# A change to a kernel

A Trainium2 kernel in Tile. Each change is traced through the code before it is run; then its result is given, and at the end why.

## The inputs

From the reference program:

~~~python
D_MODEL = 1024
BATCH = 1
SEQ = 256
DEPTH = 2
BRANCH_WIDTH = D_MODEL // 2
N_BRANCHES = 4
ATT_HEADS = 8
ATT_KV_HEADS = 2
ATT_HEAD_DIM = BRANCH_WIDTH // ATT_HEADS
ROT_DIM = ATT_HEAD_DIM // 4
ROPE_THETA = 500000.0
IDX_HEADS = 4
IDX_HEAD_DIM = 64
INDEX_TOPK = 256
Q_BLOCK = 128
RWKV_HEAD = 64
RWKV_HEADS = BRANCH_WIDTH // RWKV_HEAD
RWKV_DECAY_LORA = 32
RWKV_A_LORA = 32
RWKV_GATE_LORA = 96
RWKV_GN_EPS = 64e-5
POOL_WINDOWS = (2, 4, 8, 16)
POOL_GROUPS = len(POOL_WINDOWS)
POOL_GROUP_DIM = BRANCH_WIDTH // POOL_GROUPS
RET_HEADS = 8
RET_KEY_DIM = BRANCH_WIDTH // 2 // RET_HEADS
RET_VALUE_DIM = BRANCH_WIDTH // RET_HEADS
RET_CHUNK = 128
RET_THETA = 10000.0
RET_GN_EPS = 1e-6
D_FF = 4 * D_MODEL
NORM_EPS = 1e-5
A_COLS = (ATT_HEADS * ATT_HEAD_DIM, ATT_KV_HEADS * ATT_HEAD_DIM, ATT_KV_HEADS * ATT_HEAD_DIM,
          IDX_HEADS * IDX_HEAD_DIM, IDX_HEAD_DIM, IDX_HEADS)
C_COLS = (BRANCH_WIDTH,)
N_A = sum(A_COLS)
N_B = sum(B_COLS)
N_C = sum(C_COLS)
def setup_inputs(seed=0):
    out = dict(first_inputs(seed))
    for name, value in second_inputs(seed + 1).items():
        if name != "x":
            out[name + "_2"] = value
    return out
def setup_inputs(seed=0):
    import zlib
    import numpy as np
    out = dict(_drawn_inputs(seed))
    spreads = {}
    factors = {'rwkv_w2': 2.946,
     'rwkv_a0': 2.865,
     'rwkv_k_k': 2.706,
     'norm_mix_2': 6.007,
     'norm_ffn_2': 4.68,
     'gdn_a_log_2': 3.624,
     'gdn_o_norm_2': 8.0,
     'mla_q_norm_2': 8.0,
     'mla_kv_norm_2': 8.0,
     'final_norm_2': 2.958}
    for name, (base, spread) in spreads.items():
        noise = np.random.default_rng([zlib.crc32(name.encode()), seed]).standard_normal(out[name].shape)
        drawn = base * np.exp(spread * noise) if base else spread * noise
        out[name] = jnp.asarray(drawn.astype(out[name].dtype))
    for name, factor in factors.items():
        out[name] = (out[name] * factor).astype(out[name].dtype)
    return out
~~~

## The kernel

This version passes the check below. Parts that the changes do not touch are left out, as marked.

~~~python
import math
from contextlib import ExitStack
import numpy as np
import concourse.bacc as _bacc
import concourse.bass as bass
import concourse.tile as tile
from concourse import mybir
from concourse.bass_utils import run_bass_kernel_spmd
import concourse._compat as _compat
def _quiet(*args, **kwargs):
    pass
_compat.warn_once_per_call_stack = _quiet
_compat.log.warn_once_per_call_stack = _quiet
try:
    bass.log.warn_once_per_call_stack = _quiet
except Exception:
    pass
F = mybir.dt.float32
R = mybir.dt.float32r
I32 = mybir.dt.int32
U32 = mybir.dt.uint32
U8 = mybir.dt.uint8
AF = mybir.ActivationFunctionType
OP = mybir.AluOpType
AX = mybir.AxisListType
PSUM = bass.MemoryType.PSUM
P = 128
S = 256
D = 1024
W = 512
KAPPA = math.exp(-0.5)
MAGIC = 12582912.0
NEG = -1e30
def chunks_f(w):
    k, n = w.shape
    return w.reshape(k // P, P, n // P, P).transpose(2, 1, 0, 3)
def chunks_t(w):
    k, n = w.shape
    return w.reshape(2, 4, P, n // 256, 256).transpose(3, 0, 2, 1, 4).reshape(-1, P, 4, 256)
def chunks_r(w):
    k, n = w.shape
    return w.reshape(k // P, P, n)
def cols(v):
    return v.reshape(-1, P).T
def inv_freqs():
    f = np.float32
    a = f(500000.0) ** (-np.arange(0, 16, 2, dtype=f) / f(16))
    r = f(1.0) / (f(10000.0) ** np.linspace(0.0, 1.0, 16, dtype=f))
    b = f(10000.0) ** (-np.arange(0, 128, 2, dtype=f) / f(128))
    c = f(10000.0) ** (-np.arange(0, 64, 2, dtype=f) / f(64))
    return [x.astype(f) for x in (a, r, b, c)]
def constants():
# ... lines 53 to 78 left out
    freq = np.tile(np.concatenate(inv_freqs())[None, :], (P, 1))
    iota = np.tile(p[None, :], (P, 1))
# ... lines 81 to 86 left out
    for j in range(7):
        b = 1 << j
        bt, bs = p[:, None] // b, p[None, :] // b
        lev.append((bt % 2 == 1) & (bs == bt - 1))
    masks = np.concatenate([m4.reshape(P, -1), np.stack(lev, 1).reshape(P, -1)], 1).astype(np.float32)
    def flat(d):
        offs, arrs, o = {}, [], 0
        for k, v in d.items():
            v = v.reshape(P, -1)
            offs[k] = (o, v.shape[1])
            o += v.shape[1]
            arrs.append(v)
        return offs, np.ascontiguousarray(np.concatenate(arrs, 1).astype(np.float32))
    return flat(parts), flat(late), masks
(COFF, CARR), (LOFF, LARR), MARR = constants()
MERGE = (2, 3, 0, 1)
def _lay(names):
    o, out = 0, {}
    for n, w in names:
        out[n] = (o, w)
        o += w
    out["_n"] = o
    return out
PV1 = _lay([("an", 8), ("mu", 12), ("mu1", 1), ("mu2", 1), ("w0", 4), ("a0", 4), ("kk", 4), ("ka", 4), ("rk", 4),
            ("lng", 4), ("lnb", 4), ("ps", 4), ("gn", 4), ("gb", 32), ("mn", 8)])
PV2 = _lay([("nm", 8), ("nf", 8), ("mb", 48), ("gd", 2), ("cv", 48), ("on", 1), ("qn", 4), ("kn", 2)])
def pack(a):
    f = np.ascontiguousarray
    o = {}
    L = 2
# ... lines 117 to 131 left out
    for l in range(L):
# ... lines 133 to 136 left out
        mu2[:32, 0] = m(ad0, 32)
        pvs.append(np.concatenate([
            cols(a["attn_norm_g"][l]), cols(m(r0, 512)), cols(m(k0, 512)), cols(m(v0, 512)), mu1, mu2,
            cols(a["rwkv_w0"][l]), cols(a["rwkv_a0"][l]), cols(a["rwkv_k_k"][l]), cols(a["rwkv_k_a"][l]),
            cols(a["rwkv_r_k"][l]), cols(a["rwkv_ln_g"][l]), cols(a["rwkv_ln_b"][l]), cols(a["pool_scale"][l]),
            cols(a["ret_gn_g"][l]), cols(a["gate_b"][l].reshape(-1)), cols(a["mlp_norm_g"][l])], 1))
        sm = np.zeros((P, 1536), np.float32)
# ... lines 144 to 146 left out
        sm[:, 1024:] = a["pool_w"][l].transpose(1, 0, 2).reshape(P, 512)
        sms.append(sm)
    o["pv1"] = f(np.stack(pvs))
    o["sm1"] = f(np.stack(sms))
# ... lines 151 to 185 left out
    o["fin2"] = f(a["final_norm_2"].reshape(1, D))
    pv = []
    for l in range(L):
        d = {"nm": cols(a["norm_mix_2"][l]), "nf": cols(a["norm_ffn_2"][l]), "mb": cols(a["mod_b_2"][l])}
# ... lines 190 to 196 left out
        d["kn"] = cols(a["mla_kv_norm_2"][0])
        pv.append(np.concatenate([d[k] for k in PV2 if k != "_n"], 1))
    o["pv2"] = f(np.stack(pv))
    return o
class K:
    def __init__(s, ctx, tc, I, O, upto):
        s.ctx, s.tc, s.nc, s.I, s.O, s.upto = ctx, tc, tc.nc, I, O, upto
        s.n = 0
        s.dbg = {}
        s.xs_alloc = s.nt_alloc = None
    def pool(s, name, bufs=1, space=None, ctx=None):
        kw = dict(space=space) if space is not None else {}
        return (ctx or s.ctx).enter_context(s.tc.tile_pool(name=name, bufs=bufs, **kw))
    def t(s, pool, shape, dt=F, tag="t", bufs=None):
        s.n += 1
        kw = dict(bufs=bufs) if bufs is not None else {}
        return pool.tile(shape, dt, tag=tag, name=f"{tag}_{s.n}", **kw)
    def mm(s, shape=(P, 512)):
        return s.t(s.pmm, list(shape), F, "mm")
    def sm(s, shape=(P, 512)):
        return s.t(s.psm, list(shape), F, "sm")
    def load_w(s, src, shape):
        nc = s.nc
        n = 1
        for k in shape:
            n *= k
        raw = s.t(s.ring, [P, 1024], F, "raw", bufs=s.RAW)[:, :n]
        hi = s.t(s.ring, [P, 1024], R, "hi", bufs=s.HI)[:, :n]
        lo = s.t(s.ring, [P, 1024], R, "lo", bufs=s.HI)[:, :n]
        nc.sync.dma_start(raw, src)
        nc.scalar.copy(hi, raw)
        nc.vector.tensor_tensor(lo, raw, hi.bitcast(F), op=OP.subtract)
        v = lambda x: x.rearrange("p (a b) -> p a b", b=shape[-1]) if len(shape) == 2 else \
            x.rearrange("p (a b c) -> p a b c", b=shape[1], c=shape[2])
        return v(hi), v(lo)
    def mm3(s, out, lh, ll, rh, rl, start, stop):
        m = s.nc.tensor.matmul
        m(out, lh, rh, start=start, stop=False)
        m(out, lh, rl, start=False, stop=False)
        m(out, ll, rh, start=False, stop=stop)
    def split(s, hi, lo, src, eng=None):
        s.nc.scalar.copy(hi, src)
        s.nc.vector.tensor_tensor(lo, src, hi.bitcast(F), op=OP.subtract)
    def rsqrt(s, out, v, n, tmp):
        nc = s.nc
        nc.scalar.activation(out, v, AF.Ln)
        nc.scalar.activation(out, out, AF.Exp, scale=-0.5)
        nc.vector.tensor_tensor(tmp, out, out, op=OP.mult)
        nc.vector.tensor_tensor(tmp, tmp, v, op=OP.mult)
        nc.vector.tensor_scalar(tmp, tmp, -0.5, 1.5, op0=OP.mult, op1=OP.add)
        nc.vector.tensor_tensor(out, out, tmp, op=OP.mult)
    def setup(s):
        nc, I = s.nc, s.I
        s.RAW, s.HI = 4, 3
        s.pst = s.pool("pst")
        s.ring = s.pool("ring")
        s.pmm = s.pool("pmm", 4, PSUM)
        s.psm = s.pool("psm", 4, PSUM)
        s.x = s.t(s.pst, [P, 2, D], F, "x")
        nc.sync.dma_start(s.x, I["x"].rearrange("(t p) d -> p t d", p=P))
        cst = s.t(s.pst, [P, CARR.shape[1]], F, "cst")
        nc.sync.dma_start(cst, I["cst"])
        s.msk = s.t(s.pst, [P, MARR.shape[1]], U8, "msk")
        for i in range(2):
            mf = s.t(s.ring, [P, 1024], F, "raw", bufs=s.RAW)[:, :704]
            nc.sync.dma_start(mf, I["msk"][:, i * 704:(i + 1) * 704])
            nc.vector.tensor_copy(s.msk[:, i * 704:(i + 1) * 704], mf)
        s.c = {k: cst[:, o:o + n] for k, (o, n) in COFF.items()}
        s.ident = s.c["ident"]
        s.sel8 = s.c["sel8"].rearrange("p (b h) -> p b h", b=4)
        s.selg = s.c["selg"].rearrange("p (b h) -> p b h", b=8)
        s.selt8 = s.c["selt8"].rearrange("p (b h) -> p b h", b=4)
        s.mask4 = s.msk[:, :512]
        s.mlev = s.msk[:, 512:].rearrange("p (l c) -> p l c", l=7)
        s.ones = s.t(s.pst, [P, 1], F, "ones")
        nc.vector.memset(s.ones, 1.0)
        s.eps = {}
        for i, v in enumerate((1e-5, 1e-6, 64e-5)):
            s.eps[v] = s.t(s.pst, [P, 1], F, f"eps{i}")
            nc.vector.memset(s.eps[v], v)
        nf = COFF["freq"][1]
        pos = s.t(s.pst, [P, 2, 2], I32, "pos")
        nc.sync.dma_start(pos, I["pos"])
        posf = s.t(s.pst, [P, 2, 2], F, "posf")
        nc.vector.tensor_copy(posf, pos)
        s.cos = s.t(s.pst, [P, 2, nf], F, "cos")
        s.sin = s.t(s.pst, [P, 2, nf], F, "sin")
        with s.tc.tile_pool(name="rope", bufs=1) as rp:
            ang = s.t(rp, [P, 2, nf], F, "ang")
            q = s.t(rp, [P, 2, nf], F, "q")
            for t in range(2):
                nc.vector.tensor_scalar(ang[:, t, :24], s.c["freq"][:, :24], posf[:, 0, t:t + 1], None, op0=OP.mult)
                nc.vector.tensor_scalar(ang[:, t, 24:], s.c["freq"][:, 24:], posf[:, 1, t:t + 1], None, op0=OP.mult)
            c1 = 6.28125
            c2 = float(np.float32(2 * math.pi - c1) // np.float32(2.0 ** -22) * 2.0 ** -22)
            c2 = round((2 * math.pi - c1) * 2 ** 17) / 2.0 ** 17
            c3 = 2 * math.pi - c1 - c2
            nc.vector.tensor_scalar(q, ang, 1.0 / (2 * math.pi), MAGIC, op0=OP.mult, op1=OP.add)
            nc.vector.tensor_scalar(q, q, MAGIC, None, op0=OP.subtract)
            for c in (c1, c2, c3):
                nc.vector.scalar_tensor_tensor(ang, q, -c, ang, op0=OP.mult, op1=OP.add)
            lim = 3.1415925
            nc.vector.tensor_scalar(q, ang, lim, -lim, op0=OP.min, op1=OP.max)
            nc.scalar.activation(s.sin, q, AF.Sin)
            nc.vector.tensor_scalar(ang, ang, math.pi / 2, None, op0=OP.add)
            nc.vector.tensor_scalar(q, ang, math.pi, -2 * math.pi, op0=OP.is_gt, op1=OP.mult)
            nc.vector.tensor_tensor(ang, ang, q, op=OP.add)
            nc.vector.tensor_scalar(q, ang, lim, -lim, op0=OP.min, op1=OP.max)
            nc.scalar.activation(s.cos, q, AF.Sin)
    def rstd(s, pool, x, eps):
        nc = s.nc
        ss = s.t(pool, [P, 2], F, "ss", bufs=2)
        tmp = s.t(pool, [P, 2], F, "rt", bufs=2)
        out = s.t(pool, [P, 2], F, "rs", bufs=2)
        for t in range(2):
            junk = s.xs_alloc() if s.xs_alloc else s.t(pool, [P, D], F, "o4", bufs=s.O4)
            nc.scalar.activation(junk, x[:, t, :], AF.Square, accum_out=ss[:, t:t + 1])
        nc.vector.tensor_scalar(ss, ss, 1.0 / D, eps, op0=OP.mult, op1=OP.add)
        s.rsqrt(out, ss, 2, tmp)
        return out
    def norm_T(s, pool, eps, scale, bias=None):
        nc = s.nc
        rs = s.rstd(pool, s.x, eps)
        hi = s.t(s.pst, [P, 8, S], R, "hT", bufs=1)
        lo = s.t(s.pst, [P, 8, S], R, "lT", bufs=1)
        xs = []
        for t in range(2):
            y = s.xs_alloc() if s.xs_alloc else s.t(pool, [P, D], F, "o4", bufs=s.O4)
            nc.vector.tensor_scalar(y, s.x[:, t, :], rs[:, t:t + 1], None, op0=OP.mult)
            xs.append(y)
        for k2 in range(4):
            ps = s.mm((P, 2, S))
            for j in range(2):
                for t in range(2):
                    k = 2 * k2 + j
                    nc.tensor.transpose(ps[:, j, t * P:(t + 1) * P], xs[t][:, k * P:(k + 1) * P], s.ident)
            for j in range(2):
                k = 2 * k2 + j
                if bias is None:
                    nc.scalar.activation(hi[:, k, :], ps[:, j, :], AF.Copy, scale=scale[:, k:k + 1])
                    nc.vector.scalar_tensor_tensor(lo[:, k, :], ps[:, j, :], scale[:, k:k + 1],
                                                   hi[:, k, :].bitcast(F), op0=OP.mult, op1=OP.subtract)
                else:
                    y = s.nt_alloc() if s.nt_alloc else s.t(pool, [P, S], F, "nt", bufs=2)
                    nc.vector.tensor_scalar(y, ps[:, j, :], scale[:, k:k + 1], bias[:, k:k + 1],
                                            op0=OP.mult, op1=OP.add)
                    s.split(hi[:, k, :], lo[:, k, :], y)
        return hi, lo
    def proj_f(s, out, w, h):
        for k in range(8):
            s.mm3(out, w[0][:, k, :], w[1][:, k, :], h[0][:, k, :], h[1][:, k, :], k == 0, k == 7)
    def proj_t(s, out, w, h, t):
        for k in range(8):
            a, b = w[k // 4]
            sl = slice(t * P, (t + 1) * P)
            s.mm3(out, h[0][:, k, sl], h[1][:, k, sl], a[:, k % 4, :], b[:, k % 4, :], k == 0, k == 7)
    def block1(s):
        nc, I = s.nc, s.I
        with ExitStack() as ctx:
            s.b1 = s.pool("b1", ctx=ctx)
            late = s.t(s.b1, [P, LARR.shape[1]], F, "late")
            nc.sync.dma_start(late, I["cst1"])
            s.l = {k: late[:, o:o + n] for k, (o, n) in LOFF.items()}
            for l in range(2):
                s.layer1(l)
                if s.upto == f"b1l{l}":
                    return
            s.final(s.b1, "fin1", 1e-5)
    def final(s, pool, name, eps):
        nc = s.nc
        fw = s.t(pool, [P, D], F, "o4", bufs=s.O4)
        src = s.I[name]
        nc.sync.dma_start(fw, bass.AP(tensor=src.tensor, offset=src.offset, ap=[[0, P], [1, D]]))
        rs = s.rstd(pool, s.x, eps)
        for t in range(2):
            nc.vector.scalar_tensor_tensor(s.x[:, t, :], s.x[:, t, :], rs[:, t:t + 1], fw, op0=OP.mult, op1=OP.mult)
    def pvs(s, l):
        pv = s.t(s.b1, [P, PV1["_n"]], F, "pv", bufs=2)
        s.nc.sync.dma_start(pv, s.I["pv1"][l])
        return {k: pv[:, v[0]:v[0] + v[1]] for k, v in PV1.items() if k != "_n"}
    def weave(s, *gens):
        live = [[g, w, 0.0] for g, w in gens]
        while live:
            live.sort(key=lambda e: e[2])
            e = live[0]
            try:
                next(e[0])
                e[2] += e[1]
            except StopIteration:
                live.remove(e)
    def layer1(s, l):
        nc, I, b1 = s.nc, s.I, s.b1
        v = s.pvs(l)
        sm = s.t(b1, [P, 1536], F, "smw", bufs=1)
        nc.sync.dma_start(sm, I["sm1"][l])
        s.h = s.norm_T(b1, 1e-5, v["an"])
        s.wf, s.wt = I["wf"][l], I["wt"][l]
        s.lora(v, sm)
        s.mg = s.t(b1, [P, 8, S], F, "mg", bufs=1)
        o_b = s.o_pair()
        s.weave((s.rwkv(v, sm, o_b), s.SHARE[0]), (s.others(l, v, sm), s.SHARE[1]))
        for _ in s.merge(l, v, 3, o_b):
            pass
        items = []
        for i in range(2):
            mh = s.t(b1, [P, 4, S], R, "o4", bufs=s.O4)
            ml = s.t(b1, [P, 4, S], R, "o4", bufs=s.O4)
            for k in range(0, 4, 2):
                s.split(mh[:, k:k + 2, :], ml[:, k:k + 2, :], s.mg[:, 4 * i + k:4 * i + k + 2, :])
            items += [(mh[:, k, :], ml[:, k, :], I["wo"][l][4 * i + k]) for k in range(4)]
        s.rows_out(items)
        s.mlp(l, v)
    SHARE = (1.0, 4.0)
    def others(s, l, v, sm):
        for n, f in enumerate((lambda o: s.poolb(v, sm, o), lambda o: s.ret(v, o), s.dsa)):
            o = s.o_pair()
            yield from f(o)
            yield from s.merge(l, v, n, o)
    def f_chunk(s, i):
        return s.load_w(s.wf[i].rearrange("p a b -> p (a b)"), (8, P))
    def f_pair(s, i):
        ps = s.mm((P, 2, S))
        for j in range(2):
            s.proj_f(ps[:, j, :], s.f_chunk(i + j), s.h)
        return ps
    def t_cols(s, i):
        w = [s.load_w(s.wt[2 * i + j].rearrange("p a b -> p (a b)"), (4, 256)) for j in range(2)]
        out = []
        for t in range(2):
            ps = s.mm((P, 256))
            s.proj_t(ps, w, s.h, t)
            out.append(ps)
        return out
    def acc4(s):
        return [[s.sm() for n in range(2)] for t in range(2)]
    def rows_step(s, acc, ah, al, w, start, stop):
        for t in range(2):
            for n in range(2):
                s.mm3(acc[t][n], ah[:, t * P:(t + 1) * P], al[:, t * P:(t + 1) * P],
                      w[0][:, n * 512:(n + 1) * 512], w[1][:, n * 512:(n + 1) * 512], start, stop)
    def add_acc(s, acc, g=None, pool=None):
        nc = s.nc
        for t in range(2):
            for n in range(2):
                xs = s.x[:, t, n * 512:(n + 1) * 512]
                if g is None:
                    nc.vector.tensor_tensor(xs, xs, acc[t][n], op=OP.add)
                else:
                    y = s.t(pool, [P, 512], F, "o2", bufs=s.O2)
                    nc.vector.tensor_tensor(y, acc[t][n], g[:, n * 512:(n + 1) * 512], op=OP.mult)
                    nc.gpsimd.tensor_tensor(xs, xs, y, op=OP.add)
    def rows_out(s, items, g=None, pool=None):
        acc = s.acc4()
        n = len(items)
        for i, (ah, al, src) in enumerate(items):
            w = s.load_w(src, (1, 1024))
            s.rows_step(acc, ah, al, (w[0][:, 0, :], w[1][:, 0, :]), i == 0, i == n - 1)
        s.add_acc(acc, g, pool)
    def mlp(s, l, v):
        nc, I, b1 = s.nc, s.I, s.b1
        h = s.norm_T(b1, 1e-5, v["mn"])
        acc = s.acc4()
        q = []
        def down():
            j, ah, al = q.pop(0)
            for i in range(2):
                k = 2 * j + i
                w = s.load_w(I["dn"][l][k], (1, 1024))
                s.rows_step(acc, ah[:, i, :], al[:, i, :], (w[0][:, 0, :], w[1][:, 0, :]), k == 0, k == 31)
        for j in range(16):
            ps = s.mm((P, 2, S))
            for i in range(2):
                w = s.load_w(I["up"][l][2 * j + i].rearrange("p a b -> p (a b)"), (8, P))
                s.proj_f(ps[:, i, :], w, h)
            r = s.t(b1, [P, 2, S], F, "gate", bufs=s.GATE)
            ah = s.t(b1, [P, 2, S], R, "o2", bufs=s.O2)
            al = s.t(b1, [P, 2, S], R, "sq", bufs=s.SQ)
            nc.scalar.activation(r, ps, AF.Relu)
            nc.vector.tensor_tensor(r, r, ps, op=OP.mult)
            s.split(ah, al, r)
            q.append((j, ah, al))
            if j >= 1:
                down()
        while q:
            down()
        s.add_acc(acc)
    def merge(s, l, v, n, o):
        nc, b1 = s.nc, s.b1
        oh, ol = o
        br = MERGE[n]
        for half in range(2):
            g = []
            for i in range(2 * half, 2 * half + 2):
                ps = s.f_pair(22 + n * 8 + 2 * i)
                gt = s.t(b1, [P, 2, S], F, "gate", bufs=s.GATE)
                for j in range(2):
                    b = br * 8 + 2 * i + j
                    nc.scalar.activation(gt[:, j, :], ps[:, j, :], AF.Identity, bias=v["gb"][:, b:b + 1])
                g.append(gt)
                yield
            for gt in g:
                nc.scalar.activation(gt, gt, AF.Sigmoid)
            for i, gt in zip(range(2 * half, 2 * half + 2), g):
                w = s.load_w(s.I["wb"][l][br][i].rearrange("p a b c -> p (a b c)"), (2, 4, P))
                ps = s.mm((P, 2, S))
                for j in range(2):
                    for k in range(4):
                        s.mm3(ps[:, j, :], w[0][:, j, k, :], w[1][:, j, k, :], oh[:, k, :], ol[:, k, :],
                              k == 0, k == 3)
                m = s.mg[:, 2 * i:2 * i + 2, :]
                if n == 0:
                    nc.vector.tensor_tensor(m, gt, ps, op=OP.mult)
                else:
                    nc.vector.tensor_tensor(gt, gt, ps, op=OP.mult)
                    nc.gpsimd.tensor_tensor(m, m, gt, op=OP.add)
                yield
    def o_pair(s):
        return (s.t(s.b1, [P, 4, S], R, "oh", bufs=s.OB), s.t(s.b1, [P, 4, S], R, "ol", bufs=s.OB))
    OB, O4, O2, RA, SQ, GATE, UM = 2, 5, 4, 14, 6, 3, 1
    def o4(s, shape):
        return s.t(s.b1, [P] + list(shape), F, "o4", bufs=s.O4)
    def o2(s, shape):
        return s.t(s.b1, [P] + list(shape), F, "o2", bufs=s.O2)
    def ra(s, shape=(S,)):
        return s.t(s.b1, [P] + list(shape), F, "ra", bufs=s.RA)
    def poolb(s, v, sm, o):
        nc = s.nc
        oh, ol = o
        pad = 16
        w = pad + S
        pc = s.o4((4, w))
        nc.gpsimd.memset(pc[:, :, :pad], 0.0)
        for i in range(2):
            nc.scalar.copy(pc[:, 2 * i:2 * i + 2, pad:], s.f_pair(14 + 2 * i))
            yield
        p16 = s.l["pool16"].rearrange("p (g t) -> p g t", g=4)
        y = s.o4((4, w))
        nc.gpsimd.memset(y[:, :, :pad], 0.0)
        nc.gpsimd.tensor_tensor(y[:, :, 1:], pc[:, :, 1:], pc[:, :, :w - 1], op=OP.add)
        res = s.o4((4, S))
        z = s.o4((3, w))
        for g in range(4):
            sh = 1 << (g + 1)
            nc.vector.scalar_tensor_tensor(res[:, g, 16:], y[:, g, pad + 16:], 1.0 / sh, pc[:, g, pad + 16:],
                                           op0=OP.mult, op1=OP.subtract)
            nc.vector.tensor_tensor(res[:, g, :16], y[:, g, pad:pad + 16], p16[:, g, :], op=OP.mult)
            nc.vector.tensor_tensor(res[:, g, :16], res[:, g, :16], pc[:, g, pad:pad + 16], op=OP.subtract)
            if g < 3:
                m = 3 - g
                nc.gpsimd.tensor_copy(z[:, :m, :], y[:, g + 1:, :])
                nc.gpsimd.tensor_tensor(y[:, g + 1:, sh:], z[:, :m, sh:], z[:, :m, :w - sh], op=OP.add)
            yield
        pw = sm[:, 1024:].rearrange("p (g c) -> p g c", g=4)
        for i in range(2):
            ps = s.sm((P, 2, S))
            for j in range(2):
                g = 2 * i + j
                nc.tensor.matmul(ps[:, j, :], pw[:, g, :], res[:, g, :], start=True, stop=True)
            for j in range(2):
                g = 2 * i + j
                nc.scalar.activation(oh[:, g, :], ps[:, j, :], AF.Copy, scale=v["ps"][:, g:g + 1])
                nc.vector.scalar_tensor_tensor(ol[:, g, :], ps[:, j, :], v["ps"][:, g:g + 1], oh[:, g, :].bitcast(F),
                                               op0=OP.mult, op1=OP.subtract)
            yield
# ... lines 561 to 575 left out
    def dsa(s, o):
        nc, b1 = s.nc, s.b1
        oh, ol = o
        qk = [s.o4((16, 64)) for t in range(2)]
        vat = s.t(b1, [P, 2, 128], F, "vat", bufs=1)
        wi = s.wi
# ... lines 582 to 591 left out
        for t in range(2):
# ... lines 593 to 595 left out
            yield
        qkT = [s.o4((4, S)) for _ in range(2)]
        blk = lambda k: qkT[k // 4][:, k % 4, :]
        for k2 in range(4):
# ... lines 600 to 607 left out
        for t in range(2):
            nk = (t + 1) * P
            q = slice(t * P, (t + 1) * P)
            acc = None
            for e in range(2):
                ps = s.sm((P, 2, S))
# ... lines 614 to 616 left out
                for b in range(2):
                    hh = 2 * b + e
                    y = s.t(b1, [P, S], F, "ix", bufs=3)
                    nc.vector.tensor_scalar(y[:, :nk], ps[:, b, :nk], 0.0, wi[:, t, 64 + hh:65 + hh],
                                            op0=OP.max, op1=OP.mult)
                    if acc is None:
                        acc = y
                    else:
                        nc.gpsimd.tensor_tensor(acc[:, :nk], acc[:, :nk], y[:, :nk], op=OP.add)
            yield
            nc.vector.scalar_tensor_tensor(acc[:, nk - P:nk], cbd, 3e8, acc[:, nk - P:nk], op0=OP.mult, op1=OP.add)
            m8 = s.t(b1, [P, 8], F, "m8", bufs=2)
            for r in range(8):
                nc.vector.max(m8, acc[:, :nk])
                nc.vector.match_replace(acc[:, :nk], m8, acc[:, :nk], -3.4e38)
                if r % 2:
                    yield
            nc.vector.tensor_scalar(acc[:, :nk], acc[:, :nk], -3.35e38, NEG, op0=OP.is_gt, op1=OP.mult)
            nc.vector.tensor_tensor(acc[:, nk - P:nk], acc[:, nk - P:nk], cbd, op=OP.add)
            for g in range(2):
                p = s.o4((4, S))
                rows = slice(g * 64, g * 64 + 64)
                per = 512 // nk
                for b0 in range(0, 4, per):
# ... lines 641 to 643 left out
                    for b in range(per):
                        nc.vector.scalar_tensor_tensor(p[:, b0 + b, :nk], ps[:, b, :], 0.125, acc[:, :nk],
                                                       op0=OP.mult, op1=OP.add)
                yield
                s.softmax(b1, p, 4, nk)
                yield
                yield from s.attend(p, 4, t, [vat[:, kt, g * 64:g * 64 + 64] for kt in range(2)],
                                    oh[g * 64:g * 64 + 64, :, q], ol[g * 64:g * 64 + 64, :, q], s.o2,
                                    slice(g * 64, g * 64 + 64))
    def attend1(s, p, H, t, vs, oh, ol, alloc):
        nc = s.nc
        pT = []
        for kt in range(t + 1):
# ... lines 657 to 660 left out
            nc.scalar.copy(y, ps)
            pT.append(y)
            yield
        ps = s.sm((P, H, P))
# ... lines 665 to 668 left out
        nc.vector.tensor_tensor(ol, ps, oh.bitcast(F), op=OP.subtract)
        yield
    def attend(s, p, H, t, vs, oh, ol, alloc, rows):
        nc = s.nc
        pT = []
        for kt in range(t + 1):
# ... lines 675 to 678 left out
            nc.scalar.copy(y, ps)
            pT.append(y)
            yield
        ps = s.sm((P, H, P))
# ... lines 683 to 686 left out
        nc.vector.tensor_tensor(ol, ps[rows], oh.bitcast(F), op=OP.subtract)
        yield
    def softmax(s, pool, p, H, nk, scale=1.0):
        nc = s.nc
        mx = s.t(pool, [P, 8], F, "mx", bufs=2)
        sm = s.t(pool, [P, 8], F, "sx", bufs=2)
        nc.vector.tensor_reduce(mx[:, :H], p[:, :, :nk], axis=AX.X, op=OP.max)
        nc.vector.tensor_scalar(mx[:, :H], mx[:, :H], -scale, None, op0=OP.mult)
        for b in range(H):
            nc.scalar.activation(p[:, b, :nk], p[:, b, :nk], AF.Exp, bias=mx[:, b:b + 1], scale=scale,
                                 accum_out=sm[:, b:b + 1])
        nc.vector.reciprocal(sm[:, :H], sm[:, :H])
        for b in range(H):
            nc.vector.tensor_scalar(p[:, b, :nk], p[:, b, :nk], sm[:, b:b + 1], None, op0=OP.mult)
    def ret(s, v, o_out):
        nc, b1 = s.nc, s.b1
        oh, ol = o_out
        rqk = s.o4((2, 16, 32))
        rv = s.o4((2, 512))
        fl = lambda a: a.rearrange("p h d -> p (h d)")
        for i in range(4):
# ... lines 708 to 715 left out
        yield
        qkT = s.o4((4, S))
        for k2 in range(2):
            ps = s.sm((P, 2, S))
# ... lines 720 to 730 left out
        ps = s.sm((P, 2, 64))
# ... lines 732 to 768 left out
        sg = s.o4((4, S))
# ... lines 770 to 786 left out
        ps = s.sm((P, n, S))
        for j in range(n):
            nc.tensor.matmul(ps[:, j, :], s.c["bd64"], y[:, j, :], start=True, stop=True)
        nc.vector.tensor_tensor(y, y, ps, op=OP.subtract)
# ... lines 791 to 793 left out
        ps = s.sm((P, n, S))
        for j in range(n):
            nc.tensor.matmul(ps[:, j, :], s.selt8[:2 * n, j, :], rs, start=True, stop=True)
        nc.vector.tensor_tensor(y, y, ps, op=OP.mult)
    def head_sum(s, n, sq):
        ps = s.sm((2 * n, S))
        for j in range(n):
            s.nc.tensor.matmul(ps, s.sel8[:, j, :2 * n], sq[:, j, :], start=j == 0, stop=j == n - 1)
        return ps
    def head_rsqrt(s, pool, n, sq, scale, eps, floor=None):
        nc = s.nc
        ps = s.head_sum(n, sq)
        rs = s.t(pool, [2 * n, S], F, "h8", bufs=2)
        tm = s.t(pool, [2 * n, S], F, "h8t", bufs=1)
        vv = s.t(pool, [2 * n, S], F, "h8v", bufs=1)
        if floor is not None:
            nc.vector.tensor_scalar(vv, ps, floor, None, op0=OP.max)
        else:
            nc.vector.tensor_scalar(vv, ps, scale, eps, op0=OP.mult, op1=OP.add)
        s.rsqrt(rs, vv, S, tm)
        return rs
    def lora(s, v, sm):
        nc, b1 = s.nc, s.b1
        TT = nc.vector.tensor_tensor
        STT = nc.vector.scalar_tensor_tensor
# ... lines 819 to 822 left out
        ps = s.f_pair(0)
# ... lines 824 to 826 left out
        ps = s.sm((P, 2, P))
# ... lines 828 to 836 left out
        nc.scalar.activation(d1[96:, :], d1[96:, :], AF.Tanh)
        nc.scalar.activation(d1[:96, :], d1[:96, :], AF.Sigmoid)
        s.d1, s.d2 = d1, d2
    def rwkv(s, v, sm, o):
        for b in range(4):
            yield from s.rwkv_block(b, v, sm, o)
    def rwkv_block(s, B, v, sm, o):
        nc, b1 = s.nc, s.b1
        oh, ol = o
        TT = nc.vector.tensor_tensor
        STT = nc.vector.scalar_tensor_tensor
        TS = nc.vector.tensor_scalar
        ACT = nc.scalar.activation
# ... lines 850 to 852 left out
        raw = s.t(b1, [P, 3, 1 + S], F, "raw3", bufs=1)
# ... lines 854 to 856 left out
        yield
        ps = s.mm((P, S))
        s.proj_f(ps, s.f_chunk(i0 + 2), s.h)
        nc.scalar.copy(raw[:, 2, 1:], ps)
        yield
        mix = []
        for i in range(3):
# ... lines 864 to 866 left out
            STT(m, m, v["mu"][:, 4 * i + B:4 * i + B + 1], b, op0=OP.mult, op1=OP.add)
            mix.append(m)
        r, k, vv = mix
        yield
        sg, a = ra(), ra()
        ps = s.sm((P, S))
        nc.tensor.matmul(ps, sm[96:, B * P:(B + 1) * P], d1[96:, :], start=True, stop=True, tile_position=(96, 0))
        ACT(sg, ps, AF.Sigmoid, bias=vc("w0"))
        ps = s.sm((P, S))
        nc.tensor.matmul(ps, sm[:32, 512 + B * P:512 + (B + 1) * P], d2, start=True, stop=True)
        ACT(a, ps, AF.Sigmoid, bias=vc("a0"))
        yield
        kk, sq = ra(), ra((1, S))
# ... lines 880 to 882 left out
        ps = s.sm((P, S))
        nc.tensor.matmul(ps, s.selt8[:2, 0, :], rs, start=True, stop=True)
        TT(kk, kk, ps, op=OP.mult)
# ... lines 886 to 888 left out
        for c in range(2):
            cc = slice(c * P, (c + 1) * P)
            nc.vector.tensor_tensor_scan(x[:, cc], ones, sg[:, cc], 0.0, op0=OP.mult, op1=OP.add)
        ch = lambda z: z.rearrange("p (c t) -> p c t", c=2)
        hs = s.t(b1, [P, 2], F, "hs", bufs=2)
# ... lines 894 to 900 left out
        xm = ra()
        nc.gpsimd.tensor_tensor(xm, x, sg, op=OP.subtract)
        e1, e2, e3 = ra(), ra(), ra()
        ACT(e3, x, AF.Exp, scale=-KAPPA)
# ... lines 905 to 920 left out
        ps = s.head_sum(1, rk)
        b2 = s.t(b1, [2, S], F, "b2", bufs=1)
        nc.scalar.copy(b2, ps)
        ps = s.sm((P, S))
        nc.tensor.matmul(ps, s.selt8[:2, 0, :], b2, start=True, stop=True)
        bonus = ra()
        TT(bonus, vv, ps, op=OP.mult)
        yield
        tokm = []
        for src in (nB, Kh, vv):
# ... lines 931 to 934 left out
            nc.scalar.copy(y, ps)
            tokm.append(y)
            yield
        nBt, Kt, Vt = tokm
        um = s.t(b1, [P, 4, 4, P], F, "um", bufs=s.UM)
# ... lines 940 to 951 left out
        box = []
        yield from s.tri_inverse(b1, [um[:, u, 0, :] for u in range(4)], box)
        xt = box[0]
        m1 = None
        yt = ra((1, S))
        for c in range(2):
# ... lines 958 to 969 left out
            U = s.t(b1, [P, 2, 64], F, "rhs", bufs=4)
# ... lines 971 to 991 left out
        ps = s.sm((P, S))
# ... lines 993 to 996 left out
        TT(y, y, ps, op=OP.mult)
        s.split(oh[:, B, :], ol[:, B, :], y)
        yield
    def tri_inverse(s, pool, nLT, box):
        nc = s.nc
        n = len(nLT)
        idb = s.ident[:, None, :].to_broadcast([P, n, P])
        def sq(tag="sq"):
            return s.t(pool, [P, 4, P], F, tag, bufs=s.SQ)
        x = xt = None
        for lev in range(7):
            iy = sq()
            nc.gpsimd.tensor_copy(iy[:, :n, :], idb)
            ps = s.sm((P, 4, P))
            for u in range(n):
                nc.tensor.matmul(ps[:, u, :], nLT[u], s.ident if lev == 0 else x[:, u, :], start=True, stop=True)
            nc.vector.copy_predicated(iy[:, :n, :], s.mlev[:, lev, :][:, None, :].to_broadcast([P, n, P]), ps[:, :n, :])
            if lev > 0 and lev < 6:
                ps = s.sm((P, 4, P))
                for u in range(n):
                    nc.tensor.matmul(ps[:, u, :], xt[:, u, :], iy[:, u, :], start=True, stop=True)
                xn = sq()
                nc.scalar.copy(xn[:, :n, :], ps[:, :n, :])
            ps = s.sm((P, 4, P))
            for u in range(n):
                if lev == 0:
                    nc.tensor.transpose(ps[:, u, :], iy[:, u, :], s.ident)
                else:
                    nc.tensor.matmul(ps[:, u, :], iy[:, u, :], xt[:, u, :], start=True, stop=True)
            xtn = sq()
            nc.vector.tensor_copy(xtn[:, :n, :], ps[:, :n, :])
            x, xt = (iy if lev == 0 else (xn if lev < 6 else None)), xtn
            yield
        box.append(xt)
    def block2(s):
        nc, I = s.nc, s.I
        s.cond = s.t(s.pst, [P, 8], F, "cond")
        nc.sync.dma_start(s.cond, I["c"])
        sg = s.t(s.pst, [P, 8], F, "csg")
        nc.scalar.activation(sg, s.cond, AF.Sigmoid)
        nc.vector.tensor_tensor(s.cond, s.cond, sg, op=OP.mult)
        s.pv2, s.mod = [], []
        s.O4 = 3
        for l in range(2):
            pv = s.t(s.pst, [P, PV2["_n"]], F, f"pv2_{l}")
            nc.sync.dma_start(pv, I["pv2"][l])
            s.pv2.append({k: pv[:, v[0]:v[0] + v[1]] for k, v in PV2.items() if k != "_n"})
        for l in range(2):
            with ExitStack() as ctx:
                s.b1 = b = s.pool(f"mix{l}", ctx=ctx)
                for _ in s.modulate(l):
                    pass
                sc, sh, g = s.mod_cols(b, l, 0)
                s.h = s.norm_T(b, 1e-6, sc, sh)
                o = (s.t(b, [P, 8, S], R, "ohh", bufs=1), s.t(b, [P, 8, S], R, "oll", bufs=1))
                if l == 0:
                    s.hybrid(o)
                    src = I["hyo"]
                else:
                    s.mla(o)
                    src = I["mlo"]
                gr = s.row_of(s.t(b, [P, D], F, "o4", bufs=s.O4), g)
                s.rows_out([(o[0][:, k, :], o[1][:, k, :], src[k]) for k in range(8)], gr, b)
            if s.upto == f"b2l{l}_mix":
                return
            with ExitStack() as ctx:
                s.peer(s.pool(f"peer{l}", ctx=ctx), l)
            if s.upto == f"b2l{l}":
                return
        with ExitStack() as ctx:
            s.final(s.pool("fin", ctx=ctx), "fin2", 1e-6)
    def modulate(s, l):
        nc = s.nc
        m = s.t(s.pst, [P, 48], F, f"mod{l}")
        s.mod.append(m)
        for j in range(6):
            acc = s.t(s.b1, [P, D], F, "o4", bufs=s.O4)
            for k in range(8):
                raw = s.t(s.ring, [P, 1024], F, "raw", bufs=s.RAW)
                nc.sync.dma_start(raw, s.I["modw"][l][j][k])
                if k == 0:
                    nc.vector.tensor_scalar(acc, raw, s.cond[:, k:k + 1], None, op0=OP.mult)
                else:
                    nc.vector.scalar_tensor_tensor(acc, raw, s.cond[:, k:k + 1], acc, op0=OP.mult, op1=OP.add)
                yield
            ps = s.sm((P, 8))
            for k in range(8):
                nc.tensor.matmul(ps[:, k:k + 1], acc[:, k * P:(k + 1) * P], s.ones, start=True, stop=True)
            mb = s.pv2[l]["mb"][:, j * 8:(j + 1) * 8]
            nc.vector.tensor_tensor(m[:, j * 8:(j + 1) * 8], ps, mb, op=OP.add)
            yield
    def mod_cols(s, pool, l, half):
        m = s.mod[l]
        sh, sc, g = (m[:, (3 * half + i) * 8:(3 * half + i + 1) * 8] for i in range(3))
        y = s.t(pool, [P, 8], F, "mcol", bufs=2)
        s.nc.vector.scalar_tensor_tensor(y, sc, 1.0, s.pv2[l]["nf" if half else "nm"], op0=OP.add, op1=OP.mult)
        return y, sh, g
    def row_of(s, row, col):
        nc = s.nc
        for i in range(2):
            ps = s.mm((P, 4, P))
            for j in range(4):
                c = col[:, 4 * i + j:4 * i + j + 1]
                nc.tensor.matmul(ps[:, j, :], c.to_broadcast([P, P]), s.ident, start=True, stop=True)
            nc.scalar.copy(row[:, i * 512:(i + 1) * 512], ps.rearrange("p j c -> p (j c)"))
        return row
    def hybrid(s, o):
        s.wf, s.wt = s.I["hyf"], s.I["hyt"]
        s.weave((s.gdn(o), 1.0), (s.moba(o), 1.0))
    def gdn(s, o):
        nc, b1 = s.nc, s.b1
        TT = nc.vector.tensor_tensor
        STT = nc.vector.scalar_tensor_tensor
        TS = nc.vector.tensor_scalar
        ACT = nc.scalar.activation
        v = s.pv2[0]
        t1 = lambda tag, shape, bufs: s.t(b1, [P] + list(shape), F, tag, bufs=bufs)
        ps = s.mm((P, S))
        s.proj_f(ps, s.f_chunk(0), s.h)
        bg = s.t(b1, [64, S], F, "bg")
        ab = s.t(b1, [64, S], F, "ab")
        gc = s.t(b1, [64, S], F, "gc")
        r4 = slice(32, 36)
        ACT(bg[0:4], ps[0:4], AF.Sigmoid)
        TS(bg[r4], ps[r4], v["gd"][r4, 1:2], None, op0=OP.add)
        ACT(ab[r4], bg[r4], AF.Abs)
# ... lines 1123 to 1141 left out
        ps = s.sm((P, 2, 4))
# ... lines 1143 to 1148 left out
        for b in range(0, 12, 2):
# ... lines 1150 to 1152 left out
            for j in range(2):
# ... lines 1154 to 1156 left out
                for i in range(1, 4):
                    STT(z, raw[:, j, i:i + S], w(i), z, op0=OP.mult, op1=OP.add)
            sg = t1("sil", (2, S), 2)
            ACT(sg, y[:, b:b + 2, :], AF.Sigmoid)
            nc.gpsimd.tensor_tensor(y[:, b:b + 2, :], y[:, b:b + 2, :], sg, op=OP.mult)
            yield
        zs = t1("zs", (4, S), 1)
        for b in range(0, 4, 2):
            ps = s.f_pair(13 + b)
            ACT(zs[:, b:b + 2, :], ps, AF.Sigmoid)
            TT(zs[:, b:b + 2, :], zs[:, b:b + 2, :], ps, op=OP.mult)
            yield
        ps = s.sm((8, S))
# ... lines 1170 to 1184 left out
        of = t1("of", (4, S), 1)
        for hp in range(2):
# ... lines 1187 to 1237 left out
            box = []
            yield from s.tri_inverse(b1, [um[:, u // 2, u % 2, 0, :] for u in range(4)], box)
            xt = box[0]
            ps = s.sm((P, 2, P))
# ... lines 1242 to 1269 left out
        ps = s.sm((8, S))
# ... lines 1271 to 1287 left out
    def moba(s, o):
        nc, b1 = s.nc, s.b1
# ... lines 1290 to 1294 left out
        T = []
        for i in range(2):
# ... lines 1297 to 1300 left out
            for k2 in range(2):
# ... lines 1302 to 1306 left out
                yield
            T.append(y)
        qT, kT = T
        for t in range(2):
# ... lines 1311 to 1322 left out
            q = slice(t * P, (t + 1) * P)
            yield from s.attend1(p, 4, t, lambda b, kt: qkv[2][:, kt, b, :], o[0][:, 4:8, q], o[1][:, 4:8, q], s.o2)
    def causal(s, p, ps, nk, scale):
        nc = s.nc
        n = p.shape[1]
        if nk > P:
            nc.scalar.mul(p[:, :, :nk - P], ps[:, :, :nk - P], scale)
        nc.vector.scalar_tensor_tensor(p[:, :, nk - P:], ps[:, :, nk - P:], scale,
                                       s.c["cbd"][:, None, :].to_broadcast([P, n, P]), op0=OP.mult, op1=OP.add)
    def mla(s, o):
        nc, I, b1 = s.nc, s.I, s.b1
# ... lines 1334 to 1350 left out
        ps = s.sm((P, S))
# ... lines 1352 to 1385 left out
        for i in range(4):
            w = s.load_w(I["uqn"][i].rearrange("p a b c -> p (a b c)"), (2, 4, P))
            ps = s.mm((P, 2, S))
            for j in range(2):
                for k in range(4):
                    s.mm3(ps[:, j, :], w[0][:, j, k, :], w[1][:, j, k, :], qh[:, k, :], ql[:, k, :], k == 0, k == 3)
            nc.scalar.copy(qn[:, 2 * i:2 * i + 2, :], ps)
        for i in range(2):
            w = s.load_w(I["ukn"][i].rearrange("p a b c -> p (a b c)"), (4, 2, P))
            for j2 in range(2):
                ps = s.mm((P, 2, S))
                for jj in range(2):
                    j = 2 * j2 + jj
# ... lines 1399 to 1403 left out
        for i in range(2):
            w = s.load_w(I["uqr"][i].rearrange("p a b -> p (a b)"), (4, 256))
            for t in range(2):
                ps = s.mm((P, 256))
                sl = slice(t * P, (t + 1) * P)
                for k in range(4):
# ... lines 1410 to 1423 left out
        for i in range(2):
            w = s.load_w(I["ukv"][i].rearrange("p a b -> p (a b)"), (2, 512))
            for t in range(2):
                ps = s.mm()
                sl = slice(t * P, (t + 1) * P)
                for k in range(2):
# ... lines 1430 to 1432 left out
        def heads(t, e):
# ... lines 1434 to 1447 left out
            yield
            yield from s.attend1(p, 4, t, lambda b, kt: val[:, kt, 2 * b + e, :], o[0][:, e:e + 7:2, q],
                                 o[1][:, e:e + 7:2, q], s.o2)
        s.weave((heads(0, 0), 1.0), (heads(0, 1), 1.0))
        s.weave((heads(1, 0), 1.0), (heads(1, 1), 1.0))
    def peer(s, pool, l):
        nc, I = s.nc, s.I
        TT = nc.vector.tensor_tensor
        TS = nc.vector.tensor_scalar
        ACT = nc.scalar.activation
# ... lines 1458 to 1474 left out
        s.b1 = pool
# ... lines 1476 to 1482 left out
        def select():
# ... lines 1484 to 1489 left out
            for hf in range(2):
                sk = s.t(s.ring, [P, 1024], F, "raw", bufs=s.RAW)
                nc.sync.dma_start(sk, I["sk"][l][hf].rearrange("p a b -> p (a b)"))
                for t in range(2):
                    for b0 in range(0, 8, 4):
# ... lines 1495 to 1501 left out
            for t in range(2):
# ... lines 1503 to 1541 left out
                for z in range(2):
# ... lines 1543 to 1553 left out
                    nc.vector.tensor_reduce(af, eq, axis=AX.X, op=OP.add)
                    outs.append(af)
                    yield
                ps = s.sm((P, 3, P))
# ... lines 1558 to 1563 left out
        def up():
            src = I["pu"][l]
            for b in range(0, P, 2):
                ps = s.mm((P, 2, S))
                for j in range(2):
                    w = s.load_w(src[b + j].rearrange("p a b -> p (a b)"), (8, P))
                    s.proj_f(ps[:, j, :], w, s.h)
                ACT(av[:, b // 2].rearrange("p t j -> p j t"), ps, AF.Gelu)
                yield
        gs = select()
        for _ in range(8):
            next(gs)
        s.weave((gs, 1.0), (up(), 1.5))
        b2 = s.t(s.pst, [P, 4, 4, P], F, "hT", bufs=1)
        lt = s.t(s.pst, [P, 2048], F, "lT", bufs=1)
        b1 = lt[:, :1536].rearrange("p (n t c) -> p n t c", n=3, t=4)
        NB = 8
# ... lines 1581 to 1588 left out
        for n in range(S // 4):
            sl = slice(4 * n, 4 * n + 4)
            if 4 * n % NB == 0:
# ... lines 1592 to 1595 left out
                TT(w8[:, z], w8[:, z], col(wT[:, gs], 8), op=OP.mult)
            o2, o1 = b2[:, n % 4], b1[:, n % 3]
            for j in range(3):
                ACT(o2[:, j, :], it, AF.Abs, bias=i2T[:, 4 * n + j:4 * n + j + 1], scale=-1.0)
# ... lines 1600 to 1602 left out
            sh = [P, 4, 16, 8]
            nc.gpsimd.tensor_tensor(o1.rearrange("p t (a b) -> p t a b", a=16), a16[:, z, q, :, None].to_broadcast(sh),
                                    w8[:, z, q, None, :].to_broadcast(sh), op=OP.mult)
            ps = s.mm((P, 4, P))
            for j in range(4):
                nc.tensor.matmul(ps[:, j, :], o2[:, j, :], o1[:, j, :], start=True, stop=True)
            a = av[:, :, sl, :]
            TT(a, a, ps.rearrange("p t (b j) -> p b t j", j=2), op=OP.mult)
        ah = s.t(s.pst, [P, 4, 2, S], R, "hT", bufs=1)
        al = s.t(s.pst, [P, 4, 2, S], R, "lT", bufs=1)
        acc = s.acc4()
        for b in range(0, P, 2):
            q = (b // 2) % 4
            s.split(ah[:, q], al[:, q], av[:, b // 2].rearrange("p t j -> p j t"))
            for j in range(2):
                w = s.load_w(I["pw"][l][b + j], (1, 1024))
                s.rows_step(acc, ah[:, q, j, :], al[:, q, j, :], (w[0][:, 0, :], w[1][:, 0, :]),
                            b + j == 0, b + j == P - 1)
        gr = s.row_of(flat[:, :D], g)
        ptr[0] = 4 * D
        for t in range(2):
            for n in range(2):
                xs = s.x[:, t, n * 512:(n + 1) * 512]
                y = arena((512,))
                TT(y, acc[t][n], gr[:, n * 512:(n + 1) * 512], op=OP.mult)
                nc.gpsimd.tensor_tensor(xs, xs, y, op=OP.add)
def body(tc, I, O, upto="all"):
    with ExitStack() as ctx:
        k = K(ctx, tc, I, O, upto)
        k.setup()
        if not upto.startswith("b2") or True:
            k.block1()
        if not upto.startswith("b1"):
            k.block2()
        for t in range(2):
            tc.nc.sync.dma_start(O["out"][t * P:(t + 1) * P, :], k.x[:, t, :])
def build(upto="all", shapes=None):
    nc = _bacc.Bacc("TRN2", target_bir_lowering=False, num_devices=1)
    I = {}
    for n, a in shapes.items():
        I[n] = nc.dram_tensor(n, a.shape, mybir.dt.from_np(a.dtype), kind="ExternalInput").ap()
    O = {"out": nc.dram_tensor("out", (S, D), F, kind="ExternalOutput").ap()}
    with tile.TileContext(nc) as tc:
        body(tc, I, O, upto)
    nc.finalize()
    return nc
def kernel(**inputs):
    a = {k: np.asarray(v) for k, v in inputs.items()}
    arrays = pack(a)
    nc = build("all", arrays)
    res = run_bass_kernel_spmd(nc, [arrays], core_ids=[0])
    return res.results[0]["out"].reshape(1, S, D)
~~~

## The check

Each version is built for the chip and then run in the instruction-level simulator with its race detector on. The run must end, and the outputs must be finite and agree with the reference within bounds. A version can fail by a data race, a semaphore race, a deadlock, NaN or inf, wrong values, a read of memory that it has not written, or a refusal by the build. The simulator fills memory that was never written with NaN and refuses most reads of bytes that still belong to an earlier tile. Tile gives a tile its slot at its first write; tiles of one tag take their slots in the order in which the code first writes them, while other ready work may be reordered; a deadlock over slots is found when the kernel is built. The race detector takes semaphore waits and drains, with what follows from them, as order. Queue order serves between TensorE's matmuls and transposes, except in the row-tile case below; on another engine it does not order a compute instruction's write after an earlier compute instruction's read, whatever the distance. It also counts as data races, when nothing orders them, two engines on one PSUM bank and 32-partition quadrant, reads included; two matmuls from different row tiles of one tiling mode into one bank and quadrant; and two Pool instructions in which different Q7 cores both read or both write the same 16 partitions, the cores being counted from each operand's start partition. A wait on an engine's compute instruction covers its earlier compute instructions. Most reads of SBUF or PSUM bytes last written under another tensor's name are refused, padding included.

## Change 1, to the kernel above

~~~diff
--- before.py
+++ after.py
@@ -303,6 +303,18 @@
             nc.vector.tensor_tensor(ang, ang, q, op=OP.add)
             nc.vector.tensor_scalar(q, ang, lim, -lim, op0=OP.min, op1=OP.max)
             nc.scalar.activation(s.cos, q, AF.Sin)
+    def setup2(s):
+        nc, I = s.nc, s.I
+        s.cond = s.t(s.pst, [P, 8], F, "cond")
+        nc.sync.dma_start(s.cond, I["c"])
+        sg = s.t(s.pst, [P, 8], F, "csg")
+        nc.scalar.activation(sg, s.cond, AF.Sigmoid)
+        nc.vector.tensor_tensor(s.cond, s.cond, sg, op=OP.mult)
+        s.pv2, s.mod = [], []
+        for l in range(2):
+            pv = s.t(s.pst, [P, PV2["_n"]], F, f"pv2_{l}")
+            nc.sync.dma_start(pv, I["pv2"][l])
+            s.pv2.append({k: pv[:, v[0]:v[0] + v[1]] for k, v in PV2.items() if k != "_n"})
     def rstd(s, pool, x, eps):
         nc = s.nc
         ss = s.t(pool, [P, 2], F, "ss", bufs=2)
@@ -405,7 +417,7 @@
                 s.split(mh[:, k:k + 2, :], ml[:, k:k + 2, :], s.mg[:, 4 * i + k:4 * i + k + 2, :])
             items += [(mh[:, k, :], ml[:, k, :], I["wo"][l][4 * i + k]) for k in range(4)]
         s.rows_out(items)
-        s.mlp(l, v)
+        s.weave((s.mlp(l, v), 1.0), (s.modulate(l), 1.1))
     SHARE = (1.0, 4.0)
     def others(s, l, v, sm):
         for n, f in enumerate((lambda o: s.poolb(v, sm, o), lambda o: s.ret(v, o), s.dsa)):
@@ -463,11 +475,13 @@
                 k = 2 * j + i
                 w = s.load_w(I["dn"][l][k], (1, 1024))
                 s.rows_step(acc, ah[:, i, :], al[:, i, :], (w[0][:, 0, :], w[1][:, 0, :]), k == 0, k == 31)
+                yield
         for j in range(16):
             ps = s.mm((P, 2, S))
             for i in range(2):
                 w = s.load_w(I["up"][l][2 * j + i].rearrange("p a b -> p (a b)"), (8, P))
                 s.proj_f(ps[:, i, :], w, h)
+                yield
             r = s.t(b1, [P, 2, S], F, "gate", bufs=s.GATE)
             ah = s.t(b1, [P, 2, S], R, "o2", bufs=s.O2)
             al = s.t(b1, [P, 2, S], R, "sq", bufs=s.SQ)
@@ -476,9 +490,9 @@
             s.split(ah, al, r)
             q.append((j, ah, al))
             if j >= 1:
-                down()
+                yield from down()
         while q:
-            down()
+            yield from down()
         s.add_acc(acc)
     def merge(s, l, v, n, o):
         nc, b1 = s.nc, s.b1
@@ -1030,22 +1044,10 @@
         box.append(xt)
     def block2(s):
         nc, I = s.nc, s.I
-        s.cond = s.t(s.pst, [P, 8], F, "cond")
-        nc.sync.dma_start(s.cond, I["c"])
-        sg = s.t(s.pst, [P, 8], F, "csg")
-        nc.scalar.activation(sg, s.cond, AF.Sigmoid)
-        nc.vector.tensor_tensor(s.cond, s.cond, sg, op=OP.mult)
-        s.pv2, s.mod = [], []
         s.O4 = 3
-        for l in range(2):
-            pv = s.t(s.pst, [P, PV2["_n"]], F, f"pv2_{l}")
-            nc.sync.dma_start(pv, I["pv2"][l])
-            s.pv2.append({k: pv[:, v[0]:v[0] + v[1]] for k, v in PV2.items() if k != "_n"})
         for l in range(2):
             with ExitStack() as ctx:
                 s.b1 = b = s.pool(f"mix{l}", ctx=ctx)
-                for _ in s.modulate(l):
-                    pass
                 sc, sh, g = s.mod_cols(b, l, 0)
                 s.h = s.norm_T(b, 1e-6, sc, sh)
                 o = (s.t(b, [P, 8, S], R, "ohh", bufs=1), s.t(b, [P, 8, S], R, "oll", bufs=1))
@@ -1069,8 +1071,9 @@
         nc = s.nc
         m = s.t(s.pst, [P, 48], F, f"mod{l}")
         s.mod.append(m)
+        both = s.t(s.b1, [P, 2, D], F, "mg", bufs=1)
         for j in range(6):
-            acc = s.t(s.b1, [P, D], F, "o4", bufs=s.O4)
+            acc = both[:, j % 2]
             for k in range(8):
                 raw = s.t(s.ring, [P, 1024], F, "raw", bufs=s.RAW)
                 nc.sync.dma_start(raw, s.I["modw"][l][j][k])
@@ -1079,7 +1082,7 @@
                 else:
                     nc.vector.scalar_tensor_tensor(acc, raw, s.cond[:, k:k + 1], acc, op0=OP.mult, op1=OP.add)
                 yield
-            ps = s.sm((P, 8))
+            ps = s.mm((P, 8))
             for k in range(8):
                 nc.tensor.matmul(ps[:, k:k + 1], acc[:, k * P:(k + 1) * P], s.ones, start=True, stop=True)
             mb = s.pv2[l]["mb"][:, j * 8:(j + 1) * 8]
@@ -1630,8 +1633,8 @@
     with ExitStack() as ctx:
         k = K(ctx, tc, I, O, upto)
         k.setup()
-        if not upto.startswith("b2") or True:
-            k.block1()
+        k.setup2()
+        k.block1()
         if not upto.startswith("b1"):
             k.block2()
         for t in range(2):
~~~

### Trace

1. The diff in order.
- `setup2`: `pst` tags `cond`, `csg`, `pv2_0`, `pv2_1`, moved from `block2`.
- `layer1`: `s.mlp` becomes a generator woven with `s.modulate(l)`, weights 1.0 and 1.1.
- `mlp`: a `yield` after each up chunk and each down chunk; `down()` is driven by `yield from`.
- `block2`: loses the setup lines and its modulate loop.
- `modulate`: accumulator `both`, [P,2,D], tag `mg`, bufs=1, replaces the `o4` tile; its PSUM tile moves from `sm` to `mm`.
- `body`: `setup2`, then `block1` unconditionally.

2. Names in setup2. `s.cond` is written by the DMA of `I["c"]`, read by Sigmoid into `sg`, then multiplied in place on VectorE. Both pv2 tiles are loaded whole. `s.ones`, needed by modulate's matmuls, is memset in `setup`, which runs first. `s.mod = []` precedes both appends, and layer1(0) runs before layer1(1), so the indices 0 and 1 used by `mod_cols` are right. Does anything later reset these? The printed `block2` now only sets `s.O4 = 3`. Closed.

3. Is every generator driven? `down` now contains `yield`, so a bare call would do nothing. Both calls read `yield from down()`. `layer1` passes `s.mlp(l, v)` to `weave`, which runs until `StopIteration`; the final `s.add_acc(acc)` runs in the last `next`. The other generator is exhausted too. `mlp` has no other printed caller. Inside `down`, `j` is local, so the outer loop's `j` is untouched.

4. Interleaving. mlp yields 16*2 + 32 = 64 times; modulate yields 6*(8+1) = 54 times, 59.4 in weighted terms. At equal 0.0 the stable sort picks mlp, so norm_T and the first up chunk come first, then modulate's first raw load. They then roughly alternate, and modulate ends slightly before mlp.

5. PSUM. Could modulate starve on accumulators? `acc4` takes four `sm` tiles, all of `psm` (4 bufs), from the first rows_step to `add_acc`. An `s.sm` tile in modulate would wait for mlp's end while later work queued behind it. The new line `ps = s.mm((P, 8))` uses the other pool. There mlp holds at most one half-filled tile across a yield, while modulate writes its tile by eight matmuls and reads it by `tensor_tensor(m..., ps, mb)` with no yield between. Four mm slots against two open tiles: no cycle.

6. PSUM bits. The Trainium skill's PSUM page says a first_mm matmul clears the bits of the whole bank in its quadrants, data kept. Does a new matmul land inside an open group's bank? Modulate's tile has a bank of its own, since PSUM tiles are padded to one bank. In mlp the yield falls after `proj_f(ps[:, i, :], ...)` has finished its k=7 group, so half 0 is complete before half 1 starts. The four down groups stay open across yields in `sm` banks, which modulate never writes. Modulate's own eight single-matmul groups share one bank, each starting and stopping at once; cleared bits leave finished columns alone. Total banks: 4+4 = 8, unchanged.

7. Tag `mg`. Size: `s.mg` is 8*256*4 = 8192 bytes and `both` is 2*1024*4 = 8192 bytes. One slot. Is the old mg still needed? Its last readers are the `s.split(mh..., ml..., s.mg[...])` calls, all written before `rows_out` and the weave. The first write of `both` (j=0, k=0) waits on those splits, which depend on nothing in mlp. In layer 1 the new `s.mg` is first written at merge n=0, after layer 0's weave has ended and all matmul reads of `both` are issued. Tile's release covers those accessors. Nothing reads the old `s.mg` after `both` begins; no circular wait.

8. Halves of `both`. j=0 writes half 0 with `tensor_scalar` at k=0 over all 1024 columns, then accumulates k=1..7; the matmuls read it. j=1 uses half 1. j=2 rewrites half 0: this write follows TensorE reads of j=0, a WAR within one tile, which Tile's access tracking turns into a wait. j=5 uses half 1 after j=3. Each half is fully overwritten at k=0, so no stale or unwritten byte is read. `both[:, j % 2]` is [P, 1024], and `acc[:, k * P:(k + 1) * P]` is a valid fp32 stationary operand with `s.ones` as [P,1] moving operand, the same shapes as before.

9. Ring. `raw` has 4 slots shared by load_w and modulate. Mlp's raw is released by scalar.copy and the vector subtract; modulate's by one vector op whose inputs are `cond` and `acc`. Could the vector op wait on a matmul needing a later raw? At j=2 it waits for j=0's matmuls, which need only half 0 and ones, and an mm slot. An mm slot is freed by Relu and `tensor_tensor(r, r, ps)`, or by modulate's add; Relu waits on a `gate` slot, which is freed by the split into `o2` and `sq` slots. Mlp holds two q entries at most before `down` (j and j-1): 2 of 4 `o2`, 2 of 6 `sq`, `gate` freed after the split. The down matmuls releasing them need weights already earlier in code order. No edge points forward.

10. Other shared tags. The junk and y tiles of `norm_T` use `o4`; modulate no longer touches `o4`. `hT`/`lT` hold mlp's h throughout, and modulate never writes them. `s.x` is not touched by modulate, so `add_acc` meets nothing new. `s.b1` inside modulate resolves to the block1 pool at its first `next`; the block2 pools never see tag `mg`.

11. Space. Growth while block1 is live is at most cond 32, csg 32, pv2 2*121*4 = 968, mod 2*192 = 384, that is 1416 bytes plus padding, and only if `pst` did not already reserve those tags for its whole life. Block1's total cannot be formed, since constants, ret, lora and dsa are partly left out. The printed large items (b1 about 117 KB, pst about 31 KB, ring 40960 bytes) leave room under 208 KiB, about 212,992 bytes, for the hidden ones. A small risk stays open.

12. Lifetime of the mod results. `m` sits in `pst`, tag `mod{l}`, all 48 columns written over j=0..5, read much later by `mod_cols` in block2 under that name. Modulation depends only on `cond`, `modw`, `mb`, not on x, so computing it early gives the same numbers. In block2 the first access is `mod_cols`, with both entries present. Closed.

13. Weighing. No race, cycle or altered value follows from the printed lines. The riskiest new access is the first write of `both` over the `mg` slot together with its half reuse; it is closed by the splits preceding the weave and by tracked accesses. The open-accumulator hazard is closed by `ps = s.mm((P, 8))`. The leftover doubt is SBUF space. The forecast is a pass.

Verdict before the run: it passes the check (chance of passing: 88 in 100).

### Result

The version passed the check.

## Why change 1 passed

A near version deadlocked:

~~~text
DeadlockException: Deadlock detected!
Tile raw3_1427_7577 (needed by I-7578, InstMemset from kernel.py::868) is waiting for a slot of tag 'raw3' of pool 'b1' (bufs=1); all of that tag's slots are held by raw3_1292_6994.
Tile um_1494_7924 (needed by I-7925, InstMemset from kernel.py::954) is waiting for a slot of tag 'um' of pool 'b1' (bufs=1); all of that tag's slots are held by um_1359_7317.
Tile sm_998_5261 (needed by I-5262, InstMatmult from kernel.py::1087) is waiting for a slot of tag 'sm' of pool 'psm' (bufs=4); all of that tag's slots are held by sm_945_4973, sm_946_4974, sm_947_4975, sm_948_4976.
[cut]
~~~

From that version to this one:

~~~diff
--- before.py
+++ after.py
@@ -1083,5 +1083,5 @@
                     nc.vector.scalar_tensor_tensor(acc, raw, s.cond[:, k:k + 1], acc, op0=OP.mult, op1=OP.add)
                 yield
-            ps = s.sm((P, 8))
+            ps = s.mm((P, 8))
             for k in range(8):
                 nc.tensor.matmul(ps[:, k:k + 1], acc[:, k * P:(k + 1) * P], s.ones, start=True, stop=True)
~~~

`mlp` takes all four `psm` slots through `acc = s.acc4()`. The first `rows_step` writes them and `s.add_acc(acc)` releases them only at the end. The weave now runs `modulate` inside that span. Its first reduction comes after eight accumulation yields, weighted 8.8, while the first `rows_step` runs at `mlp`'s fifth step. So any `sm` tile `modulate` asks for must wait for `mlp`'s end.

`ps = s.mm((P, 8))` avoids this. The tile comes from `pmm`, where `mlp` keeps at most one tile over a yield, and the following `tensor_tensor` into `m` frees `modulate`'s tile promptly.

The near version differs only by `ps = s.sm((P, 8))`. Its message says `sm_998_5261` waits for tag `sm`, held by `sm_945_4973` to `sm_948_4976`, four consecutive tiles as `acc4` makes. The closing of the cycle is likely this: at j=2 the write of `both[:, 0]` waits for j=0's matmuls, `modulate`'s raw tiles then stay in the four shared `raw` slots, and `mlp`'s later weight loads and `add_acc` cannot follow. The `raw3` and `um` waits are likely downstream. The deciding rule is slot holding per tag with first writes in code order, from the check's text and the message. The near version gave no program, so nothing reached a chip.

The trace in hindsight. The forecast was right. Step 5 decided it: it found that `acc4` takes all four `psm` slots until `add_acc`, and that `ps = s.mm((P, 8))` leaves that pool; the near version's message confirms the hazard. Step 9 followed the remaining slot chain through `raw`, `gate`, `o2` and `sq`. Recounted: 64 yields against 54, weighted 59.4; 121 columns in PV2; 1416 bytes for cond, csg, pv2 and mod together; 40960 bytes of ring; 8192 bytes for each `mg` tile. Step 11 rested partly on left-out lines, and the pass settles its doubt about SBUF space.

To carry over. When work is woven into a span where an open accumulation holds every slot of a PSUM tag, check that each tile the added work requests has a tag with a slot that is free or is freed within that span.
